# A change to a kernel

A Trainium2 kernel in raw Bass. Each change is traced through the code before it is run; then its result is given, and at the end why.

## The inputs

From the reference program:

~~~python
D_MODEL = 1024
BATCH = 1
SEQ = 256
DEPTH = 2
N_MIXERS = 4
HEAD_DIM = 64
N_HEADS = D_MODEL // HEAD_DIM
ROT_DIM = HEAD_DIM // 4
ROPE_THETA = 500000.0
Q_BLOCK = 128
DIL_CONFIGS = ((128, 1), (512, 4), (2048, 16))
N_HEADS_DIL = 8
DIL_GROUP_WIDTH = N_HEADS_DIL * HEAD_DIM
DIL_IN_WIDTH = len(DIL_CONFIGS) * 3 * DIL_GROUP_WIDTH
IDX_HEADS = 8
IDX_DIM = 64
TOPK_TOKENS = 256
DSA_IN_WIDTH = 3 * D_MODEL + IDX_HEADS * IDX_DIM + IDX_DIM + IDX_HEADS
MOBA_BLOCK = 256
MOBA_TOPK = 3
MOBA_Q_CHUNK = 32
D_FF = 4 * D_MODEL
PLE_DIM = 256
EPS = 1e-6
GRID_W = 64
CTX_LEN = 256
ROPE_THETA_2 = 10000.0
N_MOD = 6
MLA_HEADS = 8
MLA_NOPE = 64
MLA_ROPE = 32
MLA_V = 64
MLA_Q_RANK = 384
MLA_KV_RANK = 256
POOL_WINDOWS = (2, 4, 8, 16)
POOL_WIDTH = 512
POOL_GROUP = POOL_WIDTH // len(POOL_WINDOWS)
MIX0_IN = MLA_Q_RANK + MLA_KV_RANK + MLA_ROPE + POOL_WIDTH
MIX0_OUT = MLA_HEADS * MLA_V + POOL_WIDTH
GQA_HEADS = 8
GQA_KV_HEADS = 2
GQA_HEAD_DIM = 128
D_FF_2 = 2816
CONV_W = 3
def setup_inputs(seed=0):
    out = dict(first_inputs(seed))
    for name, value in second_inputs(seed + 1).items():
        if name != "x":
            out[name + "_2"] = value
    return out
def setup_inputs(seed=0):
    import zlib
    import numpy as np
    out = dict(_drawn_inputs(seed))
    spreads = {}
    factors = {'g_ple': 7.303,
     'ctx_2': 2.94,
     'b_mod_2': 2.848,
     'mla_g_q_2': 8.0,
     'mla_g_kv_2': 8.0,
     'pool_scale_2': 6.97,
     'gqa_g_q_2': 8.0,
     'gqa_g_k_2': 8.0,
     'ffn_conv_b_2': 8.0}
    for name, (base, spread) in spreads.items():
        noise = np.random.default_rng([zlib.crc32(name.encode()), seed]).standard_normal(out[name].shape)
        drawn = base * np.exp(spread * noise) if base else spread * noise
        out[name] = __import__('jax').numpy.asarray(drawn.astype(out[name].dtype))
    for name, factor in factors.items():
        out[name] = (out[name] * factor).astype(out[name].dtype)
    return out
~~~

## The kernel

This version passes the check below. Parts that the changes do not touch are left out, as marked.

~~~python
from contextlib import ExitStack
import concourse.bass as bass
import numpy as np
from concourse import mybir
F32 = mybir.dt.float32
F32R = mybir.dt.float32r
I32 = mybir.dt.int32
ALU = mybir.AluOpType
ACT = mybir.ActivationFunctionType
AX = mybir.AxisListType
P = 128
D = 1024
S = 256
T2 = 2 * S
KD = D // P
# ... lines 16 to 19 left out
HEADS, HD = 16, 64
# ... lines 21 to 27 left out
SLOT = 2048
RAW = 3
SPLIT = 3
# ... lines 31 to 78 left out
class Counting:
    def __init__(self, noted):
        self.noted, self.seen, self.count, self.engine, self.sems = noted, {}, {}, {}, {}
        self.last = {}
    def raised(self, engine, family, key=None, by=1):
# ... lines 84 to 86 left out
        self.last[engine] = (family, self.count[family])
        return by
    def note(self, family, key):
        self.seen[family, key] = self.count[family]
    def end(self, engine, i):
        self.seen["end", (engine, i)] = self.last.get(engine)
    def after(self, family, key=None):
        return self.noted[family, key] if self.noted else 1
    def after_phase(self, engine, i):
        last = self.noted["end", (engine, i)] if self.noted else None
        return (self.sems[last[0]], last[1]) if last else None
# ... lines 98 to 104 stand in the diff
        for f in FAMILIES:
            C.sems[f] = ctx.enter_context(nc.semaphore(f))
        landed = [ctx.enter_context(nc.semaphore(f"landed{i}")) for i in range(RAW)]
        loaded = {n: ctx.enter_context(nc.semaphore(f"loaded_{n}")) for n in ("squares", "rows", "freq", "pos", "x", "arena", "p")}
# ... lines 109 to 115 left out
        whi = sb("whi", [P, SPLIT, SLOT], F32R)
        wlo = sb("wlo", [P, SPLIT, SLOT], F32R)
        h = sb("h", [P, KD, T2])
        uh = sb("uh", [P, KD, T2], F32R)
        ul = sb("ul", [P, KD, T2], F32R)
# ... lines 121 to 137 left out
        ps = ctx.enter_context(nc.psum_tensor("ps", [P, 8, 512], F32))
        def arena(name, shape, off, dt=F32):
            n = int(np.prod(shape[1:])) * 4
            assert off + n <= 65536, (name, off + n)
            return nc.alloc_sbuf_tensor_at(name, shape, dt, offset=HH0 + off)
        K = 1024
        rows = arena("rows", [P, 4, P], 0)
        xin = arena("xin", [P, 4, D], 4 * K)
# ... lines 146 to 167 left out
        qm = arena("qm", [P, 8, T2], 0)
        km = arena("km", [P, 8, T2], 16 * K)
        vm = arena("vm", [P, 4, 512], 32 * K)
        kr = arena("kr", [P, T2], 62 * K)
        ropem = arena("ropem", [P, 2, S], 40 * K)
        ch = arena("ch", [P, 5, T2], 42 * K, F32R)
        cl = arena("cl", [P, 5, T2], 52 * K, F32R)
        qg = arena("qg", [P, 8, S], 0)
# ... lines 176 to 184 stand in the diff
        cacc = arena("cacc", [P, 2, 512], 24 * K)
        csil = arena("csil", [P, 2, 512], 28 * K)
        def hid(buf, t, T):
            return buf[:, t * T:(t + 1) * T]
        chunks = []
        phases = []
        def linear(name, W, nk, cols, T, kind, mode="T", m=P, xin=("u", 0), kmax=8, tok0=0, k0=0, split=True, last=None):
            job = dict(kind="linear", name=name, evac=kind, T=T, mode=mode, m=m, x=xin, tok0=tok0, groups=[])
            for g, (c0, nc_) in enumerate(cols):
                grp = []
                nparts = -(-nk // kmax)
                sizes = [nk // nparts + (1 if i < nk % nparts else 0) for i in range(nparts)]
                a = 0
                for kn in sizes:
                    ck = dict(job=job, g=g, k=a, kn=kn, C=nc_, src=W[(k0 + a) * P:(k0 + a + kn) * P, c0:c0 + nc_],
                              r=len(chunks), first=a == 0, last=a + kn == nk)
                    assert kn * nc_ <= SLOT
                    chunks.append(ck)
                    grp.append(ck)
                    a += kn
                job["groups"].append(grp)
            phases.append(job)
            return job
        def phase(kind, **kw):
            phases.append(dict(kind=kind, **kw))
        def pairs(c0, n, w=256):
            return [(c0 + j, w) for j in range(0, n, w)]
        phase("init")
        for l in range(2):
# ... lines 214 to 222 left out
            else:
                Wi = A["w_in_dil"][0]
                for g in range(3):
                    linear(f"dil_qk{g}", Wi, 8, pairs(g * 1536, 1024), S, "qk2")
                    linear(f"dil_v{g}", Wi, 8, pairs(g * 1536 + 1024, 512), S, "v", mode="V")
                phase("softmax", what="dil")
                linear("dil_out", A["w_out_dil"][0], 4, pairs(0, D), S, "y")
            phases[-1].update(stat="y")
            phase("join", T=S, stat="h", gain=("g_mix_post", l))
            phase("apply", src="h", n=8, T=S, gain=("g_ffn_pre", l))
            linear(f"ff_in{l}", A["w_ff_in"][l], 8, pairs(0, DFF), S, "relu2")
            linear(f"ff_out{l}", A["w_ff_out"][l], 32, pairs(0, D), S, "y", xin=("h", 0))
# ... lines 235 to 242 stand in the diff
            if l == 0:
                phase("stats", src="h", n=8, T=T2, D=D)
            phase("apply", src="h", n=8, T=T2, mod=(l, 0))
            if l == 0:
                Wi = A["mix0_w_in_2"][0]
                linear("mix_p", Wi, 8, pairs(672, 512), T2, "mixp")
                linear("mix_c", Wi, 8, [(0, 256), (256, 256), (512, 160)], T2, "mixc")
# ... lines 250 to 312 left out
        splits = [c for c in chunks if "s" in c]
        for p in phases:
            before = phases[p["i"] - 1] if p["i"] else None
            p["barrier"] = True
# ... lines 317 to 329 stand in the diff
                p["barrier"] = False
            elif p["name"] == "uk":
                p["fed"] = lambda k, b=before["i"] - 1: (b, 3 + k)
                p["barrier"] = False
            elif p["name"] == "uv":
                p["barrier"] = False
            elif before["kind"] == "linear" and before["evac"] == "relu2":
                p["fed"] = lambda k, b=before["i"]: (b, k // 2)
                p["barrier"] = False
            elif before["kind"] == "linear" and before["evac"] == "conv":
                p["fed"] = lambda k, b=before["i"]: (b, k // 2 * 2 + 1, k % 2)
                p["barrier"] = False
            elif before["kind"] == "linear" and p["x"][0] == "u" and not before.get("stat"):
                p["barrier"] = False
        gi = 0
        for p in phases:
            if p["kind"] == "linear":
                for g in p["groups"]:
# ... lines 348 to 354 stand in the diff
                for g in p["groups"]:
                    group_sem[g[0]["gi"]] = "group_read_v" if p["evac"] in VREADS else "group_read_s"
        def late_splits(p):
# ... lines 358 to 364 stand in the diff
            while i >= 0 and phases[i]["kind"] != "linear":
                i -= 1
            return late_splits(phases[i])[1] if i >= 0 else []
        def tokens(p):
            return slice(p.get("tok0", 0), p.get("tok0", 0) + p["T"])
# ... lines 370 to 387 left out
        def operand(p, k, T, hi):
            name, off = p["x"]
            t = tokens(p)
            if name == "u":
# ... lines 392 to 400 stand in the diff
        def segs(T):
            return [(s, slice(s * S, (s + 1) * S)) for s in range(T // S)]
        def softmax_units(what):
            units = []
            if what == "dil":
                for pair in range(4):
                    for q in range(2):
                        for hd in (2 * pair, 2 * pair + 1):
# ... lines 409 to 415 left out
                            units.append(dict(prod=prod, W=3 * nk * P, mask=(0 if q == 0 else 384), vals=vals,
                                              scale=HD ** -0.5, rows=(o, o + 64), pair=pair, q=q, opair=pair, col=q * P))
# ... lines 418 to 458 left out
        def at(family, key=None):
            return C.sems[family], C.after(family, key)
        def ended(i):
            return [v for v in (C.after_phase(e, i - 1) for e in ENGINES) if v] if i and phases[i]["barrier"] else []
# ... lines 463 to 465 left out
        def _(sp):
            with nc.allow_non_contiguous_dma(reason="small"):
# ... lines 468 to 478 left out
                for l in range(2):
                    sp.dma_start(rows[0:66, 1 + l, :], A["ffn_conv_w_2"][l].rearrange("j (k p) -> (j k) p", p=P)).then_inc(loaded["rows"], 16)
                    sp.dma_start(rows[66:88, 1 + l, :], A["ffn_conv_b_2"][l:l + 1].rearrange("a (k p) -> (a k) p", p=P)).then_inc(loaded["rows"], 16)
                sp.dma_start(rows[0:96, 3, :], row(A["b_mod_2"])).then_inc(loaded["rows"], 16)
                for c in chunks:
                    r = c["r"]
                    if r >= RAW:
                        o = chunks[r - RAW]
                        if "s" in o:
                            sp.wait_ge(*at("weights_low", o["s"]))
                        else:
                            sp.wait_ge(*at("weights_used", ("mod", o["r"])))
                    dst = raw[:, r % RAW, 0:c["kn"] * c["C"]].rearrange("p (k c) -> p k c", k=c["kn"])
                    sp.dma_start(dst, c["src"].rearrange("(k p) c -> p k c", p=P)).then_inc(landed[r % RAW], 16)
                sp.wait_ge(*at("turned_copied", (phases[-1]["i"], 7)))
                for t in range(2):
                    sp.dma_start(out[0].rearrange("(t p) d -> p t d", p=P)[:, t, :], xin[:, t, :]).then_inc(stored, 16)
                sp.wait_ge(stored, 32)
        n_arena = [0]
        for p in phases:
            if p.get("name") == "dil_qk0":
                p["loads"] = [(masks[:, :], A["const_masks"])]
            if p.get("name") == "gqa_q":
# ... lines 502 to 509 stand in the diff
        @block.tensor
        def _(pe):
            def up(family, key=None):
                return C.sems[family], C.raised("tensor", family, key)
            def mm(out_, lhsT, rhs, start, stop):
                return pe.matmul(out_, lhsT, rhs, start=start, stop=stop, skip_group_check=True)
# ... lines 516 to 523 left out
            def swap_pending():
                while pending:
                    q, g = pending.pop()
                    tile, perm, _, _, r = rotation(q, g)
                    pe.wait_ge(*at("group_read_s", ("group", q["groups"][g][0]["gi"])))
                    if swaps[0] >= 2:
                        pe.wait_ge(*at("rotated", swaps[0] - 2))
                    if q["evac"] in ("qg", "kg"):
# ... lines 532 to 534 left out
                        else:
                            pe.wait_ge(*at("rotated", swaps[0] - 1))
                            mm(ps[:, 6, :], ones, sq[:, 0, :], True, True)
                            last = mm(ps[:, 7, :], ones, sq[:, 1, :], True, True)
                        last.then_inc(*up("stat_summed", ("head", swaps[0])))
                    mm(ps[0:r, 4 + swaps[0] % 2, :].rearrange("p (t c) -> p t c", t=2)[:, 0:tile.shape[1], :], perm, tile, True, True).then_inc(
                        *up("swapped", swaps[0]))
                    swaps[0] += 1
            swaps = [0]
            def linear_pe(p):
# ... lines 545 to 551 stand in the diff
                        A_ = acc(c, T)
                        if p["mode"] == "T":
                            tiles = [(j, j * p["m"], p["m"]) for j in range(c["C"] // p["m"])]
                            if c["C"] == 160:
                                tiles = [(0, 0, P), (1, 64, 96)]
                            if p["evac"] == "poolw":
# ... lines 558 to 561 left out
                            for (j, c0, m), k in steps:
                                kk = c["k"] + k
                                if g == 0 and j == 0 and p["fed"]:
                                    pe.wait_ge(*at("operand_low", p["fed"](kk)))
# ... lines 566 to 572 left out
                        else:
                            nt = T // P
                            for t in range(nt):
                                b, col = (t, 0) if nt == 2 else (t // 2, (t % 2) * 256)
                                o = ps[:, (c["gi"] % 2) * 2 + b, col:col + 256]
                                for k in range(c["kn"]):
                                    kk = c["k"] + k
                                    if g == 0 and t == 0 and p["fed"]:
                                        pe.wait_ge(*at("operand_low", p["fed"](kk)))
                                    w = [b_[:, s, k * 256:(k + 1) * 256] for b_ in (whi, wlo)]
                                    x = [operand(p, kk, T, hi)[:, t * P:(t + 1) * P] for hi in (True, False)]
                                    mm(o, x[0], w[0], k == 0, False)
                                    mm(o, x[0], w[1], False, False)
                                    last = mm(o, x[1], w[0], False, k == c["kn"] - 1)
                                if t == 0:
                                    swap_pending()
                        last.then_inc(*up("weights_used", c["s"]))
                    if g - 1 in p["mods"]:
# ... lines 591 to 597 stand in the diff
                                last = pe.transpose(ps[:, 5, k * S + t * P:k * S + (t + 1) * P], pin[:, t, k * P:(k + 1) * P], ident)
                        last.then_inc(*up("turned", (p["i"], "p")))
                    swap_pending()
                    if rotation(p, g):
                        pending.append((p, g))
# ... lines 603 to 608 stand in the diff
                if c["gi"] >= 2:
                    pe.wait_ge(*at(group_sem[c["gi"] - 2], ("group", c["gi"] - 2)))
                pe.wait_ge(*at(group_sem[c["gi"] - 1], ("group", c["gi"] - 1)))
                s = c["s"] % SPLIT
                pe.wait_ge(*at("operand_low", (p["i"] - 4, "pool")))
                for g in range(4):
                    w = [b[:, s, g * P:(g + 1) * P] for b in (whi, wlo)]
# ... lines 616 to 619 left out
                last.then_inc(*up("weights_used", c["s"]))
            def mod_products(n, pair):
                first, after = mod_batch(n)
                r0 = MOD_ROWS - 2 - 2 * (n - first)
                if n == first and n > 0:
                    pe.wait_ge(*at("mod_rows", n - 1))
                for half, c in enumerate(pair):
# ... lines 627 to 630 left out
                    last.then_inc(*up("weights_used", ("mod", c["r"])))
            def mod_turn(n):
                if not batch_ends(n):
                    return
                pe.wait_ge(*at("mod_rows", n))
                for j in range(4):
                    last = mm(ps[:, 6, MOD_ROWS * j:MOD_ROWS * (j + 1)], modrow[:, j * P:(j + 1) * P], select, True, True)
                last.then_inc(*up("mod_turned", n))
            for p in phases:
# ... lines 640 to 647 stand in the diff
                    for k in range(8):
                        if k >= 3:
                            pe.wait_ge(*at("turned_copied", ("x", k - 3)))
                        for t in range(4):
                            last = pe.transpose(ps[:, 1 + k % 3, t * P:(t + 1) * P], xin[:, t, k * P:(k + 1) * P], ident)
# ... lines 653 to 660 left out
                elif kind == "stats":
                    for k in range(p["n"]):
                        pe.wait_ge(*at("stat_squares", (i, k)))
                        mm(ps[:, 4, 0:p["T"]], ones, sq[:, k % 2, 0:p["T"]], k == 0, k == p["n"] - 1).then_inc(
                            *up("stat_summed", (i, k)))
                elif kind == "join":
                    for g in range(4):
                        square_sums(p, g)
# ... lines 669 to 674 stand in the diff
                    def z(hd):
                        o = (hd % 2) * 64
                        if hd >= 4:
                            pe.wait_ge(*at("stick_weights", (i, hd - 4)))
                        b = hd % 4
                        qh = q1[o:o + 64, hd // 2, :]
                        mm(ps[:, b, 0:256], k1[o:o + 64, hd // 2, 0:P], qh, True, False)
                        mm(ps[:, b, 256:384], k1[o:o + 64, hd // 2, P:S], qh[:, P:S], False, True).then_inc(
                            *up("scores", (i, hd)))
                    def attend(hd):
                        b = hd % 2
                        pe.wait_ge(*at("masked", (i, hd)))
                        pair, o = hd // 2, (hd % 2) * 64
                        if pair >= 2 and hd % 2 == 0:
                            pe.wait_ge(*at("operand_low", (i, pair - 2)))
                        dst = ps[o:o + 64, 4 + pair % 2, 0:S]
                        vv = [v1[:, t, hd * 64:(hd + 1) * 64] for t in range(2)]
                        mm(dst[:, 0:256], vv[0], sba[:, b, 0:256], True, False)
                        mm(dst[:, 128:256], vv[1], sba[:, b, 256:384], False, True).then_inc(
# ... lines 694 to 696 left out
                    for hd in range(HEADS):
# ... lines 698 to 700 left out
                        pe.wait_ge(*at("fail_ready", (i, hd)))
# ... lines 702 to 713 left out
                elif kind == "softmax":
                    units = softmax_units(p["what"])
                    def scores(u):
# ... lines 717 to 721 left out
                        for lhsT, rhs, col in u["prod"]:
                            width = rhs.shape[-1]
                            c0 = 0
# ... lines 725 to 780 left out
        def _(act):
            def up(family, key=None):
                return C.sems[family], C.raised("scalar", family, key)
            def own():
                return C.sems[C.last["scalar"][0]], C.last["scalar"][1]
# ... lines 786 to 802 left out
            def angles_and_conditioning():
# ... lines 804 to 810 left out
                nc.scalar.activation(silu[:, 0, :], vec[:, ROW["c_2"]:ROW["c_2"] + 8], ACT.Exp, scale=-1.0).then_inc(
                    *up("scalar_step"))
                act.wait_ge(*own())
                nc.scalar.activation(silu[:, 1, :], vec[:, ROW["c_ctx_2"]:ROW["c_ctx_2"] + 8], ACT.Exp, scale=-1.0).then_inc(
# ... lines 815 to 817 left out
            def head_rstd_pending():
                while pending:
                    q, g = pending.pop()
                    n = heads[0]
                    src, dst = ((ps[:, 6 + n % 2, :], y[:, n % 2, :]) if q["evac"] == "qg" else (ps[:, 6:8, :], y[:, 2:4, :]))
                    act.wait_ge(*at("stat_summed", ("head", n)))
                    act.wait_ge(*own())
                    nc.scalar.activation(dst, src, ACT.Ln, scale=1.0 / P, bias=small[:, 40:41]).then_inc(*up("scalar_step"))
                    act.wait_ge(*own())
                    nc.scalar.activation(dst, dst, ACT.Exp, scale=-0.5).then_inc(*up("rstd_ready", ("head", n)))
                    heads[0] += 1
            def hidden_high_conv(p, g):
                for j in range(2):
                    act.wait_ge(*at("group_read_v", (p["i"], g, j)))
                    act.wait_ge(*own())
                    nc.scalar.activation(hid(hh, g - 1 + j, p["T"]), csil[:, j, 0:p["T"]], ACT.Copy).then_inc(
                        *up("operand_high", (p["i"], g, j)))
# ... lines 835 to 841 stand in the diff
                if T == S:
                    if g >= 2:
                        act.wait_ge(*at("squares_folded" if p["kind"] == "linear" else "stat_summed", (i, g - 2)))
# ... lines 845 to 847 left out
                else:
                    if g >= 1:
                        act.wait_ge(*at("squares_folded", (i, g - 1)))
# ... lines 851 to 853 left out
            def rstd_of(p):
                act.wait_ge(*at("stat_summed", (p["i"], 3)))
                act.wait_ge(*own())
                nc.scalar.activation(lnv[:, 0:p["T"]], ps[:, 4, 0:p["T"]], ACT.Ln, scale=1.0 / D, bias=small[:, 40:41]).then_inc(
                    *up("scalar_step"))
                act.wait_ge(*own())
                nc.scalar.activation(rstd[:, 0:p["T"]], lnv[:, 0:p["T"]], ACT.Exp, scale=-0.5).then_inc(
                    *up("rstd_ready", p["i"]))
            def evac(p, grp):
                c = grp[0]
# ... lines 864 to 869 stand in the diff
                    act.wait_ge(*own())
                    nc.scalar.activation(dst, A_, ACT.Copy, scale=HD ** -0.5 if g < 4 else 1.0).then_inc(
                        *up("group_read_s", key))
                elif kind == "qk2":
                    grp_no = int(p["name"][-1])
                    act.wait_ge(*own())
                    nc.scalar.activation(qk2[:, grp_no * 8 + g * 2:grp_no * 8 + g * 2 + 2, :], A_, ACT.Copy).then_inc(
                        *up("group_read_s", key))
                elif kind == "v":
# ... lines 879 to 883 left out
                    if name == "stick_v":
                        dst = v1[:, :, g * 256:(g + 1) * 256]
                    elif name.startswith("dil_v"):
                        c0 = int(name[-1]) * 512 + g * 256
                        dst = v2[:, :, c0:c0 + 256]
                    elif name == "uv":
                        dst = vm[:, :, g * 256:(g + 1) * 256].rearrange("p (b t) c -> p b t c", b=2)
                    else:
                        dst = vg[:, :, :].rearrange("p (b t) c -> p b t c", b=2)
                    act.wait_ge(*own())
                    nc.scalar.activation(dst, src, ACT.Copy).then_inc(*up("group_read_s", key))
                elif kind == "relu2":
                    act.wait_ge(*own())
                    nc.scalar.activation(work[:, c["gi"] % 2, :, 0:S], A_, ACT.Relu).then_inc(*up("group_read_s", key))
                    if g >= 1:
                        hidden_high(p, g - 1)
# ... lines 900 to 909 stand in the diff
                        nc.scalar.activation(y[:, 2 * g:2 * g + 2, :], A_, ACT.Copy).then_inc(*up("group_read_s", key))
                    else:
                        act.wait_ge(*own())
                        nc.scalar.activation(y[:, 4, :], A_[:, 0, :], ACT.Copy).then_inc(*up("scalar_step"))
                        act.wait_ge(*own())
                        nc.scalar.activation(kr[0:96, :], A_[0:96, 1, :], ACT.Copy).then_inc(*up("group_read_s", key))
                elif kind == "mixp":
                    for j in range(2):
                        act.wait_ge(*own())
                        nc.scalar.activation(pbuf[:, 2 * g + j, :, PAD:PAD + S], A_[:, j, :].rearrange("p (s c) -> p s c", s=2), ACT.Copy).then_inc(
                            *up("group_read_s", key if j else None))
                elif kind == "uq":
                    act.wait_ge(*own())
                    nc.scalar.activation(qm[0:96, 2 * g:2 * g + 2, :], A_[0:96], ACT.Copy).then_inc(*up("group_read_s", key))
                elif kind == "uk":
                    for par in range(2):
                        act.wait_ge(*own())
                        nc.scalar.activation(km[0:64, 4 * g + par:4 * g + 4:2, :], A_[64 * par:64 * par + 64], ACT.Copy).then_inc(
                            *up("group_read_s", key if par else None))
                elif kind in ("qg", "kg"):
                    n = heads[0] + len(pending)
                    dst, gain_, sq_ = ((qg[:, 2 * g:2 * g + 2, :], "gqa_g_q", sq[:, g % 2, :].rearrange("p (t c) -> p t c", t=2)) if kind == "qg"
# ... lines 932 to 935 left out
                    nc.scalar.activation(sq_, A_, ACT.Square).then_inc(*up("stat_squares", ("head", n)))
# ... lines 937 to 962 left out
            def mod_rows(n, pair):
# ... lines 964 to 969 left out
            for p in phases:
# ... lines 971 to 1011 left out
                elif kind == "apply":
                    for k in range(p["n"]):
                        act.wait_ge(*at("normed", (i, k)))
                        dst = ch if p.get("dst") == "c" else uh
# ... lines 1016 to 1023 left out
                        nc.scalar.activation(dst[:, k_, 0:p["T"]], y[:, p.get("s0", 0) + k, 0:p["T"]], ACT.Copy).then_inc(
# ... lines 1025 to 1028 left out
                elif kind == "linear":
                    for grp in p["groups"]:
# ... lines 1031 to 1041 left out
                        if p["evac"] in ("qg", "kg"):
                            pending.append((p, grp[0]["g"]))
                        elif rotation(p, grp[0]["g"]):
                            heads[0] += 1
                        if grp[0]["g"] in p["mods"]:
                            mod_rows(*p["mods"][grp[0]["g"]])
                        if not already and grp[-1]["s"] + SPLIT not in early + late:
# ... lines 1049 to 1055 stand in the diff
                                *up("operand_high", (i, "p")))
                    if p.get("stat"):
                        squares_of(p, 3)
                        for s in early:
# ... lines 1060 to 1065 left out
                elif kind == "stick":
                    def ex(hd):
# ... lines 1068 to 1072 left out
                        nc.scalar.activation(sbe[:, b, :], sbt[:, b, :], ACT.Exp, scale=-1.0).then_inc(*up("scalar_step"))
                        if hd >= 2:
                            act.wait_ge(*at("fail_ready", (i, hd - 2)))
                        act.wait_ge(*own())
                        nc.scalar.activation(sbl[:, b, :], sbe[:, b, :], ACT.Ln, bias=1.0).then_inc(
                            *up("weights_exp", (i, hd)))
                    def high(pair):
                        act.wait_ge(*at("attended", (i, 2 * pair + 1)))
                        act.wait_ge(*own())
                        nc.scalar.activation(uh[:, pair, 0:S], ps[:, 4 + pair % 2, 0:S], ACT.Copy).then_inc(
# ... lines 1083 to 1171 left out
        def _(dve):
            def up(family, key=None):
                return C.sems[family], C.raised("vector", family, key)
            def own():
                return C.sems[C.last["vector"][0]], C.last["vector"][1]
# ... lines 1177 to 1199 left out
            def evac(p, grp):
                c = grp[0]
                T, kind, i, g = p["T"], p["evac"], p["i"], c["g"]
                key = ("group", c["gi"])
                A_ = acc(c, T)
                if kind == "y":
                    dve.wait_ge(*at("weights_used", grp[-1]["s"]))
                    dve.wait_ge(*own())
                    nc.vector.tensor_copy(y[:, 2 * g:2 * g + 2, 0:T], A_).then_inc(*up("group_read_v", key))
                elif kind == "relu2":
                    dve.wait_ge(*at("group_read_s", key))
                    w = work[:, c["gi"] % 2, :, 0:S]
                    yy = y[:, 2 * (g % 2):2 * (g % 2) + 2, 0:S]
                    dve.wait_ge(*own())
                    nc.vector.tensor_tensor(yy, w, w, ALU.mult).then_inc(*up("normed", (i, g)))
                    if g >= 1:
                        hidden_low(p, g - 1)
# ... lines 1217 to 1233 stand in the diff
                elif kind in ("gated", "gated2"):
                    dve.wait_ge(*at("weights_used", grp[-1]["s"]))
                    src = A_
                    if kind == "gated2":
                        src = y[:, 2 * g:2 * g + 2, 0:T]
                        dve.wait_ge(*own())
                        nc.vector.tensor_tensor(src, A_, src, ALU.add).then_inc(*up("vector_step"))
                    l, which = p["mod"]
                    for j in range(2):
                        for s_, sl in segs(T):
                            k = 2 * g + j
                            dve.wait_ge(*own())
                            nc.vector.scalar_tensor_tensor(h[:, k, sl], src[:, j, sl], mod_at(l, which, k, s_), h[:, k, sl], ALU.mult, ALU.add).then_inc(
                                *up("group_read_v", key))
                elif kind == "poolw":
                    for t in range(4):
# ... lines 1250 to 1252 left out
                        nc.vector.scalar_tensor_tensor(ul[:, 4 + t, :], ps[:, t, :], sc, uh[:, 4 + t, :].bitcast(F32), ALU.mult, ALU.subtract).then_inc(
# ... lines 1254 to 1284 left out
                nc.vector.tensor_scalar(silu[:, :, :], silu[:, :, :], 1.0, None, ALU.add).then_inc(*up("vector_step"))
# ... lines 1286 to 1307 left out
                    nc.vector.tensor_tensor(tile, tile, wide(cos), ALU.mult).then_inc(*up("vector_step"))
# ... lines 1309 to 1311 left out
                        t, rs = ((tile, y[:, swaps[0] % 2, :].rearrange("p (t c) -> p t c", t=2)) if q["evac"] == "qg"
                                 else (kg[:, :, :], y[:, 2:4, :]))
# ... lines 1314 to 1337 left out
                        nc.vector.tensor_tensor(a, a, rcount[:, g, :], ALU.mult).then_inc(*up("vector_step"))
# ... lines 1339 to 1348 left out
                    nc.vector.tensor_tensor(total, total, pair[0], ALU.add).then_inc(*up("vector_step"))
# ... lines 1350 to 1352 left out
            def mod_keep(n):
                if not batch_ends(n):
                    return
                first, after = mod_batch(n)
                l, c0, c1 = first // 12, first % 12, (after - 1) % 12 + 1
                sums = ps[:, 6, 0:4 * MOD_ROWS].rearrange("p (j c s) -> p c j s", j=4, s=2)
                dst = modc[:, l, 4 * c0:4 * c1, :].rearrange("p (c j) s -> p c j s", j=4)
# ... lines 1360 to 1363 left out
                    nc.vector.tensor_tensor(dst[:, :, :, s_], sums[:, 0:c1 - c0, :, s_], base, ALU.add).then_inc(*up("mod_kept", n))
# ... lines 1365 to 1368 left out
                        nc.vector.tensor_scalar(scales, scales, 1.0, None, ALU.add).then_inc(*up("mod_kept", n))
            for p in phases:
# ... lines 1371 to 1383 left out
                    nc.vector.tensor_copy(ang[:, :], posi[:, :]).then_inc(*up("vector_step"))
                    dve.wait_ge(*own())
                    nc.vector.tensor_scalar(ang[:, :], ang[:, :], freq[:, 0:1], None, ALU.mult).then_inc(*up("vector_step"))
# ... lines 1387 to 1411 left out
                        nc.vector.tensor_scalar(t, t, -3.1415925, None, ALU.max).then_inc(*up("normed", "angles"))
# ... lines 1413 to 1433 left out
                            nc.vector.tensor_tensor(d, src[:, k, 0:T], rstd[:, 0:T], ALU.mult).then_inc(*up("normed", (i, k)))
# ... lines 1435 to 1441 left out
                elif kind == "join":
                    for g in range(4):
                        for k in (2 * g, 2 * g + 1):
                            dve.wait_ge(*own())
                            nc.vector.scalar_tensor_tensor(y[:, k, 0:S], y[:, k, 0:S], gain(p, k), rstd[:, 0:S], ALU.mult, ALU.mult).then_inc(
# ... lines 1447 to 1449 left out
                        nc.vector.tensor_tensor(hh_, hh_, y[:, 2 * g:2 * g + 2, 0:S], ALU.add).then_inc(
                            *up("tiles_ready", (i, g)))
                elif kind == "linear":
                    for grp in p["groups"]:
# ... lines 1454 to 1459 left out
                        if p.get("stat") and g >= 1:
# ... lines 1461 to 1463 left out
                        if grp[-1]["s"] + SPLIT not in early + late:
                            split_low(grp[-1]["s"] + SPLIT)
                        if p["evac"] == "mixc" and g == 0:
# ... lines 1467 to 1473 stand in the diff
                                *up("operand_low", (i, "p")))
                        if p["evac"] == "uq":
                            part = kr[64:96, :].rearrange("p (o c) -> p o c", o=1).to_broadcast([32, 2, T2])
                            dve.wait_ge(*own())
                            nc.vector.tensor_copy(km[64:96, 2 * g:2 * g + 2, :], part).then_inc(*up("vector_step"))
# ... lines 1479 to 1485 left out
                elif kind == "stick":
                    def fail(hd):
                        b = hd % 2
                        dve.wait_ge(*at("weights_exp", (i, hd)))
                        if hd >= 2:
                            dve.wait_ge(*at("fail_summed", (i, hd - 2)))
                        dve.wait_ge(*own())
                        nc.vector.scalar_tensor_tensor(sbf[:, b, :], ps[:, hd % 4, 0:384], 0.0, sbl[:, b, :], ALU.max, ALU.add).then_inc(
# ... lines 1494 to 1496 left out
                        nc.vector.tensor_tensor(f, f, past2, ALU.mult).then_inc(*up("fail_ready", (i, hd)))
# ... lines 1498 to 1502 left out
                        nc.vector.scalar_tensor_tensor(a, a, 1.0, past2, ALU.min, ALU.mult).then_inc(*up("masked", (i, hd)))
# ... lines 1504 to 1540 left out
                        nc.vector.tensor_reduce(small[:, 4 + b:5 + b], src, AX.X, ALU.max).then_inc(*up("vector_step"))
                        dve.wait_ge(*own())
                        nc.vector.tensor_scalar(small[:, b:b + 1], small[:, 4 + b:5 + b], -u["scale"], None, ALU.mult).then_inc(
                            *up("max_ready", (i, n)))
# ... lines 1545 to 1600 left out
def kernel(**inputs):
# ... lines 1602 to 1606 left out
    def program(noted):
        nc = bacc.Bacc("TRN2", target_bir_lowering=False, num_devices=1, dynamic_dma_scratch_size=1024)
        A = {n: nc.dram_tensor("in_" + n, a.shape, mybir.dt.from_np(a.dtype), kind="ExternalInput").ap()
# ... lines 1610 to 1616 left out
~~~

## The check

Each version is built for the chip and then run in the instruction-level simulator with its race detector on. The run must end, and the outputs must be finite and agree with the reference within bounds. A version can fail by a data race, a semaphore race, a deadlock, NaN or inf, wrong values, a read of memory that it has not written, or a refusal by the build. The simulator fills memory that was never written with NaN and refuses most reads of bytes that still belong to an earlier tile.

## Change 1, to the kernel above

~~~diff
--- before.py
+++ after.py
@@ -98,7 +98,7 @@
 FAMILIES = """weights_high weights_low weights_used scalar_step vector_step
  group_read_s group_read_v operand_high operand_low stat_squares stat_summed rstd_ready
  normed moved rotated swapped scores weights_exp weights_normed turned turned_copied attended
- max_ready fail_ready fail_summed stick_weights masked mod_rows mod_turned mod_kept gated_silu tiles_ready squares_folded""".split()
+ ple_done max_ready fail_ready fail_summed stick_weights masked mod_rows mod_turned mod_kept gated_silu tiles_ready squares_folded""".split()
 def build(nc, A, out, noted, dry_stop=None):
     C = Counting(noted)
     with ExitStack() as ctx:
@@ -176,9 +176,8 @@
         kg = arena("kg", [P, 2, T2], 8 * K)
         vg = arena("vg", [P, 4, S], 12 * K)
         ropeg = arena("ropeg", [P, 2, S], 16 * K)
-        pin = arena("pin", [P, 2, S], 0)
-        ph_ = arena("ph", [P, 2, S], 2 * K, F32R)
-        pl_ = arena("pl", [P, 2, S], 4 * K, F32R)
+        pin, ph_, pl_ = y[:, 0:2, S:T2], uh[:, 0:2, S:T2], ul[:, 0:2, S:T2]
+        pp = arena("pp", [P, KD, S], 16 * K)
         ge = arena("ge", [P, 2, 2, S], 8 * K)
         work = sb("work", [P, 2, 2, S])
         modrow = lnv[:, :]
@@ -235,8 +234,8 @@
             phases[-1].update(stat="y")
             phase("join", T=S, stat="h", gain=("g_ffn_post", l))
             phase("apply", src="h", n=8, T=S, gain=("g_ple", l))
+            linear(f"ple{l}", A["w_ple"][l], 2, [(0, D)], S, "ple", xin=("u", 0), tok0=S)
             linear(f"gate{l}", A["w_ple_gate"][l], 8, pairs(0, D), S, "gate")
-            linear(f"ple{l}", A["w_ple"][l], 2, pairs(0, D), S, "addgated", xin=("p", 0))
             phases[-1].update(stat="h")
         for l in range(2):
             Tt = T2 if l == 0 else S
@@ -317,13 +316,16 @@
             if p["kind"] != "linear":
                 continue
             p["fed"] = None
-            if before["kind"] == "apply" and before.get("dst") != "c":
+            if before["kind"] == "apply" and before.get("dst") != "c" and p["evac"] != "ple":
                 p["fed"] = lambda k, b=before["i"]: (b, k)
                 p["barrier"] = False
             elif p["name"] == "pool_w":
                 p["barrier"] = False
-            elif p["evac"] == "addgated":
-                p["fed"] = lambda k, b=before["i"]: (b, "p")
+            elif p["evac"] == "ple":
+                p["fed"] = lambda k, b=p["i"] - 3: (b, "p")
+                p["barrier"] = False
+            elif p["evac"] == "gate":
+                p["fed"] = lambda k, b=p["i"] - 2: (b, k)
                 p["barrier"] = False
             elif p["name"] == "uq":
                 p["fed"] = lambda k, b=before["i"]: (b, k)
@@ -348,7 +350,7 @@
                     for c in g:
                         c["gi"] = gi
                     gi += 1
-        VREADS = {"y", "gated", "gated2", "addgated", "conv", "poolw"}
+        VREADS = {"y", "gated", "gated2", "conv", "poolw"}
         group_sem = {}
         for p in phases:
             if p["kind"] == "linear":
@@ -358,7 +360,7 @@
             if p["kind"] != "linear" or phases[p["i"] + 1]["kind"] in ("linear", "final", "dump") or phases[p["i"] + 1]["mods"]:
                 return [], []
             s = p["groups"][-1][-1]["s"]
-            return ([s + 1], [s + 2, s + SPLIT]) if p["name"] == "dil_out" or p["evac"] == "addgated" else ([], [s + SPLIT])
+            return ([s + 1], [s + 2, s + SPLIT]) if p["name"] == "dil_out" else ([], [s + SPLIT])
         def waiting_splits(i):
             if phases[i]["kind"] == "linear" or i + 1 >= len(phases) or phases[i + 1]["kind"] != "linear":
                 return []
@@ -392,9 +394,7 @@
                 return (uh if hi else ul)[:, off + k, t]
             if name == "h":
                 return hid(hh if hi else hl, off + k, T)
-            if name == "c":
-                return (ch if hi else cl)[:, off + k, t]
-            return (ph_ if hi else pl_)[:, k, :]
+            return (ch if hi else cl)[:, off + k, t]
         def acc(g, T, cols=None):
             b = (g["gi"] % 2) * 2
             return ps[:, b:b + 2, 0:T]
@@ -502,8 +502,8 @@
                 p["loads"] = [(ropeg[:, :, :], A["const_rope2"][:, 2 * S:].rearrange("p (j c) -> p j c", j=2))]
             if p.get("name") == "mix_p":
                 p["loads"] = [(rcount[:, :, :], A["const_rcount"].rearrange("p (g c) -> p g c", g=4))] + [(ropem[:, :, :], A["const_rope2"][:, 0:2 * S].rearrange("p (j c) -> p j c", j=2))]
-            if p.get("name", "").startswith("gate"):
-                p["loads"] = [(pin[:, :, :], A["p"][int(p["name"][4:]), 0].rearrange("(t p) d -> p t d", p=P))]
+            if p.get("name", "").startswith("ff_in"):
+                p["loads"] = [(pin[:, :, :], A["p"][int(p["name"][5:]), 0].rearrange("(t p) d -> p t d", p=P))]
             for _ in p.get("loads", ()):
                 n_arena[0] += 1
             p["arena_value"] = 16 * n_arena[0]
@@ -545,7 +545,9 @@
                 T = p["T"]
                 for g, grp in enumerate(p["groups"]):
                     for c in grp:
-                        if c["first"] and c["gi"] >= 2:
+                        if p["evac"] == "gate" and c["first"] and g < 2:
+                            pe.wait_ge(*at("moved", ("ple", p["i"] - 1, 2 * g + 1)))
+                        elif c["first"] and c["gi"] >= 2:
                             pe.wait_ge(*at(group_sem[c["gi"] - 2], ("group", c["gi"] - 2)))
                         pe.wait_ge(*at("weights_low", c["s"]))
                         s = c["s"] % SPLIT
@@ -591,7 +593,7 @@
                         mod_turn(p["mods"][g - 1][0])
                     if g in p["mods"]:
                         mod_products(*p["mods"][g])
-                    if p["name"].startswith("gate") and g == 1:
+                    if p["name"].startswith("ff_out") and g == 1:
                         pe.wait_ge(loaded["arena"], p["arena_value"])
                         for k in range(2):
                             for t in range(2):
@@ -603,6 +605,24 @@
                 if p.get("stat"):
                     pe.wait_ge(*at("squares_folded", (p["i"], 3)))
                     mm(ps[:, 4, 0:T], ones, rstd[:, 0:T], True, True).then_inc(*up("stat_summed", (p["i"], 3)))
+            def ple_pe(p):
+                c = p["groups"][0][0]
+                pe.wait_ge(*at("weights_low", c["s"]))
+                for before in (2, 1):
+                    pe.wait_ge(*at(group_sem[c["gi"] - before], ("group", c["gi"] - before)))
+                pe.wait_ge(*at("operand_low", p["fed"](0)))
+                s = c["s"] % SPLIT
+                for g in range(4):
+                    for j in range(2):
+                        o = ps[:, g, j * S:(j + 1) * S]
+                        for k in range(2):
+                            c0 = k * D + (2 * g + j) * P
+                            w = [b[:, s, c0:c0 + P] for b in (whi, wlo)]
+                            x = [operand(p, k, S, hi) for hi in (True, False)]
+                            mm(o, w[0], x[0], k == 0, False)
+                            mm(o, w[0], x[1], False, False)
+                            last = mm(o, w[1], x[0], False, k == 1)
+                    last.then_inc(*(up("ple_done", (p["i"], g)) if g < 3 else up("weights_used", c["s"])))
             def pool_pe(p):
                 c = p["groups"][0][0]
                 pe.wait_ge(*at("weights_low", c["s"]))
@@ -640,8 +660,9 @@
                 kind, i = p["kind"], p["i"]
                 if kind != "linear":
                     swap_pending()
-                for sem, value in ended(i):
-                    pe.wait_ge(sem, value)
+                if kind != "apply":
+                    for sem, value in ended(i):
+                        pe.wait_ge(sem, value)
                 if kind == "init":
                     pe.wait_ge(loaded["squares"], 16)
                     pe.wait_ge(loaded["x"], 32)
@@ -669,6 +690,8 @@
                 elif kind == "linear":
                     if p["evac"] == "poolw":
                         pool_pe(p)
+                    elif p["evac"] == "ple":
+                        ple_pe(p)
                     else:
                         linear_pe(p)
                 elif kind == "stick":
@@ -835,7 +858,7 @@
             def squares_of(p, g):
                 T, i = p["T"], p["i"]
                 src = y if p["stat"] == "y" else h
-                if p["kind"] == "linear" and p["evac"] != "addgated":
+                if p["kind"] == "linear" and p["evac"] != "gate":
                     act.wait_ge(*at("group_read_v", ("group", p["groups"][g][0]["gi"])))
                 else:
                     act.wait_ge(*at("tiles_ready", (i, g)))
@@ -864,6 +887,13 @@
                 T, kind, i, g = p["T"], p["evac"], p["i"], c["g"]
                 key = ("group", c["gi"])
                 A_ = acc(c, T)
+                if kind == "ple":
+                    for q in range(4):
+                        act.wait_ge(*(at("ple_done", (i, q)) if q < 3 else at("weights_used", c["s"])))
+                        act.wait_ge(*own())
+                        nc.scalar.activation(pp[:, 2 * q:2 * q + 2, :], ps[:, q, :].rearrange("p (t c) -> p t c", t=2), ACT.Copy).then_inc(
+                            *up("moved", ("ple", i, q)))
+                    return
                 act.wait_ge(*at("weights_used", grp[-1]["s"]))
                 if kind == "qk1":
                     dst = (q1 if g < 4 else k1)[:, (g % 4) * 2:(g % 4) * 2 + 2, :]
@@ -900,10 +930,13 @@
                     if g == len(p["groups"]) - 1:
                         hidden_high(p, g)
                 elif kind == "gate":
-                    if g >= 2:
-                        act.wait_ge(*at("normed", ("gate", i, g - 2)))
-                    act.wait_ge(*own())
-                    nc.scalar.activation(ge[:, g % 2, :, :], A_, ACT.Exp, scale=-1.0).then_inc(*up("group_read_s", key))
+                    e = ge[:, g % 2, :, :]
+                    act.wait_ge(*own())
+                    nc.scalar.activation(e, A_, ACT.Exp, scale=-1.0).then_inc(*up("group_read_s", key))
+                    act.wait_ge(*own())
+                    nc.scalar.activation(e, e, ACT.Ln, bias=1.0).then_inc(*up("scalar_step"))
+                    act.wait_ge(*own())
+                    nc.scalar.activation(y[:, 2 * g:2 * g + 2, 0:S], e, ACT.Exp, scale=-1.0).then_inc(*up("moved", ("gate", i, g)))
                 elif kind == "mixc":
                     if g < 2:
                         act.wait_ge(*own())
@@ -1049,7 +1082,7 @@
                             split_high(grp[-1]["s"] + SPLIT)
                         if p["name"] == "stick_qk" and grp[0]["g"] == 0:
                             angles_and_conditioning()
-                        if p["name"].startswith("gate") and grp[0]["g"] == 2:
+                        if p["name"].startswith("ff_out") and grp[0]["g"] == 2:
                             act.wait_ge(*at("turned", (i, "p")))
                             act.wait_ge(*own())
                             nc.scalar.activation(ph_[:, :, :], ps[:, 5, :].rearrange("p (k c) -> p k c", k=2), ACT.Copy).then_inc(
@@ -1217,17 +1250,10 @@
                     if g == len(p["groups"]) - 1:
                         hidden_low(p, g)
                 elif kind == "gate":
-                    dve.wait_ge(*at("group_read_s", key))
-                    gg = ge[:, g % 2, :, :]
-                    dve.wait_ge(*own())
-                    nc.vector.tensor_scalar(gg, gg, 1.0, None, ALU.add).then_inc(*up("vector_step"))
-                    dve.wait_ge(*own())
-                    nc.vector.reciprocal(y[:, 2 * g:2 * g + 2, 0:S], gg).then_inc(*up("normed", ("gate", i, g)))
-                elif kind == "addgated":
-                    dve.wait_ge(*at("weights_used", grp[-1]["s"]))
+                    dve.wait_ge(*at("moved", ("gate", i, g)))
                     yy = y[:, 2 * g:2 * g + 2, 0:S]
                     dve.wait_ge(*own())
-                    nc.vector.tensor_tensor(yy, A_, yy, ALU.mult).then_inc(*up("group_read_v", key))
+                    nc.vector.tensor_tensor(yy, pp[:, 2 * g:2 * g + 2, :], yy, ALU.mult).then_inc(*up("vector_step"))
                     hh_ = h[:, 2 * g:2 * g + 2, 0:S]
                     dve.wait_ge(*own())
                     nc.vector.tensor_tensor(hh_, hh_, yy, ALU.add).then_inc(*up("tiles_ready", (i, g)))
@@ -1467,7 +1493,7 @@
                             pool_windows(p)
                         if p["name"] == "stick_qk" and g == 0:
                             conditioning()
-                        if p["name"].startswith("gate") and g == 2:
+                        if p["name"].startswith("ff_out") and g == 2:
                             dve.wait_ge(*at("operand_high", (i, "p")))
                             dve.wait_ge(*own())
                             nc.vector.tensor_tensor(pl_[:, :, :], ps[:, 5, :].rearrange("p (k c) -> p k c", k=2), ph_[:, :, :].bitcast(F32), ALU.subtract).then_inc(
~~~

### Trace

1. The diff, hunk by hunk.
 - FAMILIES: adds `ple_done`.
 - Buffers: `pin`, `ph_`, `pl_` move to tokens S:T2 of `y`, `uh`, `ul`, tiles 0 and 1. New `pp` [P,8,256] is at arena 16K to 24K.
 - Phases: `ple{l}` now precedes `gate{l}`, with one group of 1024 columns, xin `u`, tok0=S.
 - Fed rules: `ple` is fed by phase i-3, `gate` by i-2. VREADS, `late_splits` and `operand` lose the old names.
 - Load: `pin` is loaded at `ff_in` instead of `gate`.
 - PE: `gate` groups 0 and 1 wait on `moved`. Transposes of `pin` move to `ff_out` g==1. New `ple_pe` writes banks 0 to 3. The `ended` waits are skipped at `apply`.
 - ACT: a `ple` copy from PSUM to `pp`. `gate` becomes Exp, Ln, Exp into `y`. `squares_of` tests `gate`. The `ph_` copy moves to `ff_out`.
 - DVE: `gate` multiplies `pp` by `y` and adds to `h`. The `pl_` subtract moves to `ff_out`.

2. Does the new chunk fit and use the right indices? `kn=2`, C=1024, and 2*1024=2048 meets `assert kn * nc_ <= SLOT`. In the slot, `c0 = k * D + (2 * g + j) * P` reaches at most 1024+7*128+128=2048. `operand(p, k, S, hi)` gives `uh[:, k, 256:512]`, the bytes of `ph_`. Shapes agree.

3. Do the fed phases exist? The order is ff_out, join, apply, ple, gate. For ple, i-3 is ff_out, whose ACT and DVE raise `operand_high` and `operand_low` under `(i, "p")`. For gate, i-2 is apply, which raises `(i, k)`. The first branch excludes `ple`, and gate's `before` is linear, so both reach their new branches. Keys match.

4. Do the staging buffers collide with live data? ff_in, ff_out, join and apply here use T=S, tokens 0:256, while staging uses 256:512. `ph_` waits on `turned`, `pl_` on `operand_high`, and ple on `operand_low`. The loader's lines before writing `pin` are left out, so nothing is concluded about them. `pp` at 16K overlaps hidden data. It is written only after `ple_done`, and ple matmuls follow all ff_out matmuls on PE, which complete in program order. That overlap closes.

5. Does skipping `ended` at `apply` on PE expose a later linear? A linear fed by apply waits for `operand_low` (apply, 0) before its first product, and that increment is raised from the apply phase. `ple_pe` itself waits for groups gi-1 and gi-2, ff_out's last two, whose `group_read_v` frees banks 0 to 3; join sums are in bank 4. The ple write is covered.

6. Splits: for ff_out with last chunk s, `late_splits` gives [s+3]. ple is s+1 and gate group 0 is s+2, both split at earlier chunks, so `weights_low` for gate group 0 does not depend on ple's evacuation. No cycle shows. It also means that wait supplies no ordering against the `pp` copies.

7. Which banks does gate use against ple? `ple_pe` puts quarter q in bank q: `o = ps[:, g, j * S:(j + 1) * S]`. ACT copies q=0,1,2,3 in order and raises `moved` after each. Gate's destination is `acc`: `b = (g["gi"] % 2) * 2`, banks b and b+1. Its wait is
 `pe.wait_ge(*at("moved", ("ple", p["i"] - 1, 2 * g + 1)))`,
so group 0 waits for quarter 1 and group 1 for quarter 3. That suits group 0 only if it lands in banks 0 and 1, which needs an even gi. Is it even in both layers?

8. Count gi from gate0 group 0 to gate1 group 0. gate0 has 4 groups. Each of three dil_qk has 1024/256=4 and each dil_v 512/256=2, so 18. dil_out has 4, ff_in1 4096/256=16, ff_out1 4, ple1 has 1. The total is 4+18+4+16+4+1=47, which is odd. The two gates therefore start at opposite parities, whatever the left-out stick lines contain. In one layer group 0 writes banks 2 and 3.

9. Which layer? Stick's linears are left out, but its evacuations suggest 8 qk groups (`g < 4` to q1, the rest k1), 4 v and 4 out. With 16 and 4 for the feed-forward, ple0 is gi 36 and gate0 starts at 37: banks 2 and 3. ple1 is then 83 and gate1 starts at 84: banks 0 and 1, which is right.

10. Follow layer 0. PE finishes ple and reaches gate group 0. When ACT raises `moved` for quarter 1, ACT still has to read banks 2 and 3 for quarters 2 and 3. Could another wait hold PE? `weights_low` is settled by step 6. `operand_low` (apply, k) comes from DVE's apply, and ACT's high copies precede its ple copies in ACT's program, so it says nothing about quarters 2 and 3. The group wait on gi-2 is bypassed by the new `if`, and ple never raises `group_read_s`. Nothing orders ACT's read of banks 2 and 3 before PE's write. Bank and quadrants coincide; the Trainium skill's PSUM page says that a TensorE write beside another engine's access there raises a collision and is not arbitrated.

11. Group 1 in that layer writes banks 0 and 1 and waits for quarter 3, more than enough. Groups 2 and 3 wait for gate's own `group_read_s`. Only group 0 is uncovered.

12. Remaining places. ACT's gate writes to `y` follow `weights_used` of gate, whose first tile waited for every `operand_low` of apply, so apply's reads of `y` are finished. `ge` slots are rewritten by ACT alone, with `own()` waits. DVE reads `y` after `moved` for gate, and ACT's `pp` copies precede that increment. `tiles_ready` feeds `squares_of`. These close.

13. The governing fault is the parity assumption. In one of the layers, by the counts layer 0, gate's first group overwrites PSUM banks that ACT is still due to copy into `pp`, with no ordering wait. Wrong values could follow, but the race detector should meet the unordered accesses first. Forecast: a data race on PSUM.

Verdict before the run: it fails with a data race (chance of passing: 5 in 100).

### Result

The version failed with a data race.

~~~text
PsumBankConflict: PSUM bank conflict (core 0): PE WRITE(ps) and the earlier Activation READ(ps) both use PSUM bank 2, partitions 0-31, and nothing orders them: the earlier instruction is Activation instruction #249 and engine PE is only synchronized with Activation instructions through #248.
Prior Instruction I-13170 : ACT Activation wait:S[moved]>=2 out=[dt.float32@pp_84_set+1024:[[2048, 128], [1, 512]]] in=[dt.float32@ps_set+1024:[[4096, 128], [1, 512]], 0, 1, 0] func=ActivationFunctionType.Copy  update:S[moved]++1
Current Instruction I-3542 :  PE Matmult wait:S[operand_low]>=42 out=[dt.float32@ps_set+1024:[[4096, 128], [1, 256]]] in=[dt.float32r@uh_set:[[4096, 128], [1, 256]], dt.float32r@whi_set+2048:[[6144, 128], [1, 128]]] start_tensor_calc=True stop_tensor_calc=False tile_size=(128, 128) tile_position=(0, 0) 
~~~

## Trying a fix

Steps 7 to 10 found this. Activation #249 copies quarter 2 (`ps_set+1024`, 1024/512 = bank 2, into `pp_84_set+1024`). The PE Matmult, gate0 group 0, writes bank 2 while ordered only through #248, quarter 1. The wait needs the parity of `gi`.

~~~diff
--- before.py
+++ after.py
@@ -547,5 +547,5 @@
                     for c in grp:
                         if p["evac"] == "gate" and c["first"] and g < 2:
-                            pe.wait_ge(*at("moved", ("ple", p["i"] - 1, 2 * g + 1)))
+                            pe.wait_ge(*at("moved", ("ple", p["i"] - 1, 2 * (c["gi"] % 2) + 1)))
                         elif c["first"] and c["gi"] >= 2:
                             pe.wait_ge(*at(group_sem[c["gi"] - 2], ("group", c["gi"] - 2)))
~~~

An odd `gi` writes banks 2 and 3 and now waits for quarter 3; an even one writes banks 0 and 1 and waits for quarter 1. Both layers are covered. ACT's copies do not depend on gate's products, so no cycle is added. The main risk is a second fault behind this one, such as the moved `pin` load or the skipped `ended` waits, whose neighbouring code is partly left out. Chance of passing: 77 in 100.

The patched version passed the check.

The pass confirms that the parity-indexed wait removes the reported conflict, and no second fault showed; the patched version was not run on a chip. It cures the fault by making each of gate's first two groups wait for the last copy out of its own pair of banks. Where gate starts at an odd `gi`, group 0 waits for the last two quarter copies, which read the two banks that it writes. The first run's message bears out that this is gate0. The reported copy waits for `moved` at 2, its own two earlier copies, and by layer 1 the four ple copies and four gate writes of layer 0 would already have raised that count to at least 8.

## Why change 1 failed

The deciding rule is the check's: accesses by two engines to one PSUM bank and partitions must be ordered. The Trainium skill's PSUM page agrees that the chip does not arbitrate them and raises `PSUM_COLLISION`. Before the change, ple's groups rotated banks too, and `group_sem[c["gi"] - 2]` named the last reader of the same pair. On a chip, PE could overwrite quarters 2 and 3 before they are copied (not run).

The trace in hindsight. Steps 7 to 10 decided it: banks by `gi` parity against a wait by group number, then no other wait holding PE. The count of 47 in step 8 holds on recounting from printed lines.

Step 9 rested on left-out stick lines when it put the ples at 36 and 83; the first run's wait for `moved` at 2 confirms layer 0, though not those two numbers. Step 4 left open what orders the `pin` load, and step 6 leaned partly on unprinted split lines. The pass of the patched version shows no complaint from the check on either.

To carry over. When a special wait replaces a rotating PSUM-bank wait, compute the bank from the same index that the destination uses, and count the group parity at every instance of the phase.
